# A change to a kernel

A Trainium2 kernel in raw Bass. Each change is traced through the code before it is run; then its result is given, and at the end why.

## The inputs

From the reference program:

~~~python
D_MODEL = 1024
BATCH = 1
SEQ = 256
DEPTH = 2
CHUNK = 64
Q_BLOCK = 128
HEAD_DIM = 64
EPS = 1e-6
ROPE_THETA = 500000.0
ROPE_DIMS = HEAD_DIM // 4
A_HEADS = 4
A_VDIM = 2 * HEAD_DIM
B_HEADS = 8
B_LEFT_CHUNKS = 8
B_BAND = (B_LEFT_CHUNKS + 1) * CHUNK
REL_CLIP = 128
C_HEADS = 8
BRANCH_WIDTH = 512
N_BRANCH = 3
PEER_HEADS = 8
N_KEYS = 128
N_EXPERTS = N_KEYS * N_KEYS
PEER_QDIM = 256
PEER_HALF = PEER_QDIM // 2
PEER_TOPK = 16
PEER_TOKEN_BLOCK = 128
A_QK_W = A_HEADS * 2 * HEAD_DIM
A_V_W = A_HEADS * A_VDIM
B_W = B_HEADS * HEAD_DIM
C_W = C_HEADS * HEAD_DIM
GATE_W = N_BRANCH * D_MODEL
SPLIT_SIZES = (A_QK_W, A_QK_W, A_V_W, B_W, B_W, B_W, C_W, C_W, C_W, GATE_W)
SPLIT_POINTS = tuple(int(v) for v in np.cumsum(SPLIT_SIZES)[:-1])
IN_COLS = sum(SPLIT_SIZES)
kernel_name = 'hybrid_diff_band_stickbreak_peer'
_drawn_inputs = setup_inputs
def setup_inputs(seed: int = 0) -> dict:
    key = jax.random.key(seed)
    ks = jax.random.split(key, 20)
    nrm = lambda k, shape, sc: jax.random.normal(k, shape, jnp.float32) * sc
    gain = lambda k, shape: 1.0 + 0.02 * jax.random.normal(k, shape, jnp.float32)
    return {
        'x': nrm(ks[0], (BATCH, SEQ, D_MODEL), 1.0),
        'norm1_g': gain(ks[1], (DEPTH, D_MODEL)),
        'w_in': nrm(ks[2], (DEPTH, D_MODEL, IN_COLS), D_MODEL ** -0.5),
        'a_qnorm_g': gain(ks[3], (DEPTH, HEAD_DIM)),
        'a_knorm_g': gain(ks[4], (DEPTH, HEAD_DIM)),
        'lam_q1': nrm(ks[5], (DEPTH, HEAD_DIM), 0.1),
        'lam_k1': nrm(ks[6], (DEPTH, HEAD_DIM), 0.1),
        'lam_q2': nrm(ks[7], (DEPTH, HEAD_DIM), 0.1),
        'lam_k2': nrm(ks[8], (DEPTH, HEAD_DIM), 0.1),
        'a_subln_g': gain(ks[9], (DEPTH, A_VDIM)),
        'b_qnorm_g': gain(ks[10], (DEPTH, HEAD_DIM)),
        'b_knorm_g': gain(ks[11], (DEPTH, HEAD_DIM)),
        'b_rel_bias': nrm(ks[12], (DEPTH, B_HEADS, 2 * REL_CLIP + 1), 0.1),
        'w_branch': nrm(ks[13], (DEPTH, N_BRANCH, BRANCH_WIDTH, D_MODEL), BRANCH_WIDTH ** -0.5),
        'w_out': nrm(ks[14], (DEPTH, D_MODEL, D_MODEL), D_MODEL ** -0.5),
        'norm2_g': gain(ks[15], (DEPTH, D_MODEL)),
        'peer_wq': nrm(ks[16], (DEPTH, D_MODEL, PEER_HEADS * PEER_QDIM), D_MODEL ** -0.5),
        'peer_subkeys': nrm(ks[17], (DEPTH, 2, PEER_HEADS, N_KEYS, PEER_HALF), PEER_HALF ** -0.5),
        'peer_u': nrm(ks[18], (DEPTH, N_EXPERTS, D_MODEL), D_MODEL ** -0.5),
        'peer_v': nrm(ks[19], (DEPTH, N_EXPERTS, D_MODEL), PEER_HEADS ** -0.5),
    }
def setup_inputs(seed=0):
    import zlib
    import numpy as np
    out = dict(_drawn_inputs(seed))
    spreads = {}
    factors = {'b_qnorm_g': 4.161, 'b_knorm_g': 4.197}
    for name, (base, spread) in spreads.items():
        noise = np.random.default_rng([zlib.crc32(name.encode()), seed]).standard_normal(out[name].shape)
        drawn = base * np.exp(spread * noise) if base else spread * noise
        out[name] = __import__('jax').numpy.asarray(drawn.astype(out[name].dtype))
    for name, factor in factors.items():
        out[name] = (out[name] * factor).astype(out[name].dtype)
    return out
~~~

## The kernel

This version passes the check below. Parts that the changes do not touch are left out, as marked.

~~~python
import math
from contextlib import ExitStack
import numpy as np
import concourse.bass as bass
from concourse import mybir
D, T, LAYERS = 1024, 256, 2
P = 128
TT = T // P
KC = D // P
HD = 64
A_HEADS, B_HEADS, C_HEADS = 4, 8, 8
PEER_HEADS, KEYS, TOPK = 8, 128, 16
REL = 128
SLOTS, SLOT = 4, 1024
N_QKV, N_GATE, N_BR, N_OUT, N_WQ = 36, 24, 12, 8, 16
N_STREAM = N_QKV + N_GATE + N_BR + N_OUT + N_WQ
PAIRS = KEYS // 2
EARLY = 18
FILL = 8
KEPT = FILL + EARLY
LATE = PAIRS - KEPT
N_EARLY = 2 * EARLY
N_LAYER = N_STREAM + 4 * PAIRS
N_HI = N_LAYER - 2 * FILL
N_DVE = N_HI - N_EARLY
N_V = N_STREAM + 4 * LATE
ROUNDS = N_LAYER // SLOTS
N_USED = 27 + 12 + 6 + 8
UP_ORDER = (2, 1, 0)
GROUP = 8
FILL_AT, FILL_TAKEN = (3, 7), 7
EPS = 1e-6
SCALE = HD ** -0.5
NEG = -1e30
C_N1, C_N2, C_SUB, C_LAMI, C_OML, C_COS, C_SIN = 0, 8, 16, 17, 18, 19, 35
C_GAIN, C_LAM = 51, 307
N_PAR = 563
TOK, VV, QKT, GATE, YT, MRG, BIAS, SCR = 0, 6144, 9216, 15360, 21504, 24576, 26624, 28672
ROPE, LAMW, PAR, MASKS = MRG, MRG + 256, SCR + 3072, SCR + 3072 + 608
SRING, PTR, YSQ, YAN, UPT = 0, 1536, 2560, 3584, 4608
PQT, SSB, CAND, EQ, TOPV, TOPI, TOPF, BV, BP, PAB, PABF, BEST_D = (
# ... lines 42 to 44 left out
    def __init__(self, sem, per_layer, start=0):
        self.sem, self.per_layer, self.start = sem, per_layer, start
    def at(self, layer, n):
        return layer * self.per_layer + (self.start + n)
class Count:
    def __init__(self):
        self.n = 0
    def one(self, ins):
        self.n += 1
def build(nc, x_in, stream, w_u, w_v, subk, params, bias_in, out):
    F = mybir.dt.float32
    FR = mybir.dt.float32r
    U32 = mybir.dt.uint32
    BF = mybir.dt.bfloat16
    ALU = mybir.AluOpType
    ACT = mybir.ActivationFunctionType
    AX = mybir.AxisListType
    ctx = ExitStack()
    with ctx:
        def sb(name, shape, dt=F):
            return ctx.enter_context(nc.sbuf_tensor(name, shape, dt))
        def sem(name):
            return ctx.enter_context(nc.semaphore(name))
        def overlay(*tensors):
            with ExitStack() as region:
                return [region.enter_context(nc.sbuf_tensor(n, shape, dt)) for n, shape, dt in tensors]
# ... lines 71 to 76 left out
        rstd = sb("rstd", [P, 2])
# ... lines 78 to 93 left out
        w_lo = sb("w_lo", [P, SLOTS, SLOT], FR)
# ... lines 95 to 106 left out
        ps = ctx.enter_context(nc.psum_tensor("ps", [P, 8, 512], F))
        def view(off, *shape):
            n = int(np.prod(shape))
            v = arena[:, off:off + n]
            names = "abcd"[:len(shape)]
            if len(shape) == 1:
                return v
            spec = f"p ({' '.join(names)}) -> p {' '.join(names)}"
            return v.rearrange(spec, **dict(zip(names, shape)))
# ... lines 116 to 121 left out
        xs = view(MRG, TT, D)
# ... lines 123 to 128 left out
        ce = view(YT, 6, 512)
# ... lines 130 to 148 left out
        G = view(0, KEYS, T)
        htmp = view(TOK, 4, 512)
        par = view(PAR, N_PAR)
        strict, below, ones = (view(MASKS + P * k, P) for k in range(3))
# ... lines 153 to 169 left out
        masks_ready = Signal(sem("masks_ready"), 1)
# ... lines 171 to 178 left out
        rstd_ready = Signal(sem("rstd_ready"), 4)
        xs_ready = Signal(sem("xs_ready"), 4)
        normT_mm = Signal(sem("normT_mm"), 8)
        gained = Signal(sem("gained"), 8)
        hT_hi_ready = Signal(sem("hT_hi_ready"), 8)
        hT_ready = Signal(sem("hT_ready"), 8)
        proj_mm = Signal(sem("proj_mm"), 48)
        proj_ev = Signal(sem("proj_ev"), 48)
        sq_ready = Signal(sem("sq_ready"), 8)
        ss_ready = Signal(sem("ss_ready"), 8)
        qkrs_ready = Signal(sem("qkrs_ready"), 8)
        qk_normed = Signal(sem("qk_normed"), 8)
        logs_ready = Signal(sem("logs_ready"), 2)
        keep_ready = Signal(sem("keep_ready"), 2)
        later_mm = Signal(sem("later_mm"), 6)
        loga_ready = Signal(sem("loga_ready"), 6)
        a_exp = Signal(sem("a_exp"), 6)
        a_ready = Signal(sem("a_ready"), 6)
        cout_mm = Signal(sem("cout_mm"), 2)
        yc_ready = Signal(sem("yc_ready"), 2)
        score_mm = Signal(sem("score_mm"), 16)
        smax_ready = Signal(sem("smax_ready"), 16)
        exp_ready = Signal(sem("exp_ready"), 16)
        prob_ready = Signal(sem("prob_ready"), 16)
        probT_mm = Signal(sem("probT_mm"), 16)
        probT_ready = Signal(sem("probT_ready"), 16)
# ... lines 205 to 237 left out
        dve_chain, act_chain, pool_chain = sem("dve_chain"), sem("act_chain"), sem("pool_chain")
        dve_loop = sem("dve_loop")
        seen_sp, seen_dve, seen_pool, seen_pe = sem("seen_sp"), sem("seen_dve"), sem("seen_pool"), sem("seen_pe")
        stored = sem("stored")
        M_CT, M_G0, M_CZ, M_G4, M_ABT, M_G8 = 18, 22, 26, 32, 36, 44
        def proj_bank(m):
            if m >= M_G8:
                return (1, 1, 0, 1)[m - M_G8]
            return m % 8 if m < 18 else (m - 18) % 4
        def gate_m(g):
            return (M_G0, M_G4, M_G8)[g // 4] + g % 4
# ... lines 249 to 263 left out
        SCORE_BANK = (2, 6)
        GATE_STEPS = (0, 1, 2, 3, 7, 8, 11, 12)
        def by_head(i):
            return (i % 8) // 4, i % 4
        def c_heads(c):
            if c < 2:
                return 1, c, [c + 2 * j for j in range(4)]
            par_, g = (c - 2) % 2, (c - 2) // 2
            return 0, par_, [par_ + 4 * g, par_ + 4 * g + 2]
# ... lines 273 to 276 left out
            def load(layer, n, slot, source, signal=w_ready):
                sp.wait_ge(signal.sem, signal.at(layer, n))
                sp.sem_inc(seen_sp, 1)
                sp.dma_start(raw[:, slot, :], source).then_inc(w_loaded[slot].sem, 16)
# ... lines 281 to 286 left out
                def load_u(j, n, slot, signal=w_ready):
                    load(layer, n, slot, w_u[bass.ds(layer * KEYS + j, 1), :, :].rearrange("a p n -> p (a n)"), signal)
                def load_v(j, n, slot):
                    load(layer, n, slot, w_v[bass.ds(layer, 1), :, bass.ds(j, 1), :].rearrange(
                        "a p b n -> p (a b n)"))
# ... lines 292 to 319 left out
        def _(pool):
            own = Count()
            def fill(t, value):
                own.one(nc.gpsimd.memset(t, value).then_inc(pool_chain, 1))
            fill(ident[:], 0.0)
            fill(blockmask[:], 0.0)
            fill(half_neg[:], -0.5)
            pool.wait_ge(pool_chain, own.n)
            own.one(nc.gpsimd.affine_select(out=ident[:], in_=ident[:], compare_op=ALU.not_equal, fill=1.0,
                                              base=0, pattern=[[-1, P]], channel_multiplier=1).then_inc(pool_chain, 1))
            own.one(nc.gpsimd.memset(blockmask[0:64, P + 64:2 * P], NEG).then_inc(pool_chain, 1))
            own.one(nc.gpsimd.iota(iota[:], pattern=[[1, P]], base=0, channel_multiplier=0,
                                     allow_small_or_imprecise_dtypes=True).then_inc(pool_chain, 1))
# ... lines 333 to 339 left out
            with pool.Fori(0, LAYERS) as layer:
                pool.wait_ge(layer_done.sem, layer_done.at(layer, 0))
                pool.sem_inc(seen_pool, 1)
                def inverse_root(dst, src, count, wait_for, n, ready):
                    pool.wait_ge(wait_for.sem, wait_for.at(layer, n))
                    pool.sem_inc(seen_pool, 1)
                    own.one(nc.gpsimd.tensor_scalar(dst, src, 1.0 / count, EPS, ALU.mult, ALU.add).then_inc(pool_chain, 1))
                    pool.wait_ge(pool_chain, own.n)
                    nc.gpsimd.tensor_tensor(dst, dst, half_neg[:, 0:dst.shape[-1]], ALU.pow
                                            ).then_inc(ready.sem, 1)
                for t in range(TT):
                    inverse_root(rstd[:, t:t + 1], ssq[:, t:t + 1], D, squared, t + 1, rstd_ready)
                for mask in (ones, strict, below):
                    own.one(nc.gpsimd.memset(mask, 1.0).then_inc(pool_chain, 1))
                pool.wait_ge(pool_chain, own.n)
                own.one(nc.gpsimd.affine_select(out=strict, in_=strict, compare_op=ALU.is_gt, fill=0.0, base=0,
                                                pattern=[[1, P]], channel_multiplier=-1).then_inc(pool_chain, 1))
                nc.gpsimd.affine_select(out=below, in_=below, compare_op=ALU.is_gt, fill=0.0, base=0,
                                        pattern=[[-1, P]], channel_multiplier=1).then_inc(masks_ready.sem, 1)
                pool.wait_ge(bias_loaded.sem, bias_loaded.at(layer, 16))
                pool.sem_inc(seen_pool, 1)
                nc.gpsimd.tensor_tensor(bias[:], bias[:],
                                        blockmask[:].unsqueeze(1).broadcast_to([P, B_HEADS, 2 * P]),
                                        ALU.add).then_inc(bias_ready.sem, 1)
                for i in range(8):
                    inverse_root(qk_rs[:, i, :], qk_ss[:, i, :], HD, ss_ready, i + 1, qkrs_ready)
                for t in range(TT):
                    inverse_root(ya_rs[:, t, :], ya_ss[:, t, :], P, ya_ssr, t + 1, ya_rsr)
                for t in range(TT):
                    inverse_root(rstd[:, t:t + 1], ssq[:, t:t + 1], D, squared, TT + t + 1, rstd_ready)
                own.one(nc.gpsimd.memset(G[:, 2 * LATE:2 * (LATE + FILL), :], 1.0).then_inc(pool_chain, 1))
                with pool.Fori(0, N_EARLY // SLOTS) as r:
                    for i in range(SLOTS):
                        pool.wait_ge(hi_ready.sem, hi_ready.at(layer, r * SLOTS + (N_STREAM + i + 1)))
                        pool.sem_inc(seen_pool, 1)
                        nc.gpsimd.tensor_tensor(w_lo[:, i, :], raw[:, i, :], w_hi[:, i, :].bitcast(F), ALU.subtract
                                                ).then_inc(early_ready.sem, 1)
                pool.wait_ge(early_mm.sem, early_mm.at(layer, EARLY - 1))
                pool.sem_inc(seen_pool, 1)
# ... lines 379 to 381 left out
                with pool.Fori(0, FILL // 2) as it:
                    for k in range(2):
                        for b in range(8):
# ... lines 385 to 389 left out
                            if b == FILL_TAKEN:
# ... lines 391 to 395 left out
                                nc.gpsimd.tensor_tensor(pair, pair, fill_h[:, k, :].rearrange("p (a b) -> p a b", a=2),
                                                        ALU.mult).then_inc(fill_used.sem, 1)
                                pool.wait_ge(fill_used.sem, fill_used.at(layer, it * 2 + (k + 1)))
                                pool.sem_inc(seen_pool, 1)
# ... lines 400 to 403 left out
        def _(pe):
# ... lines 405 to 407 left out
            def product(out_, left, right, start, stop, group=False):
                mm(out_, left[0], right[0], start=start, stop=False, skip_group_check=group)
                mm(out_, left[0], right[1], start=False, stop=False, skip_group_check=group)
                return mm(out_, left[1], right[0], start=False, stop=stop, skip_group_check=group)
            pe.wait_ge(constants, 1)
            def transposes(dst, src, count):
                for q in range(count):
                    last = nc.tensor.transpose(dst[:, q * P:(q + 1) * P], src[:, q * P:(q + 1) * P], ident[:])
                return last
            with pe.Fori(0, LAYERS) as layer:
                def norm_transposes(which):
                    for n in range(4):
                        t, half = n // 2, n % 2
                        if half == 0:
                            pe.wait_ge(xs_ready.sem, xs_ready.at(layer, 2 * which + t + 1))
                        transposes(ps[:, n, :], xs[:, t, half * 512:(half + 1) * 512], 4
                                   ).then_inc(normT_mm.sem, 1)
                def by_token(lhs, bank, n0, signal, first_wait, lhs_wait=lambda k: None):
                    for k in range(4):
                        pe.wait_ge(w_ready.sem, w_ready.at(layer, n0 + k + 1))
# ... lines 428 to 440 left out
                def by_feature(bank, n0, signal, parts=(0, 1)):
                    for c2 in parts:
                        pe.wait_ge(w_ready.sem, w_ready.at(layer, n0 + c2 + 1))
                        for kc in range(KC):
                            last = product(ps[:, bank, c2 * T:(c2 + 1) * T],
                                           [w[:, (n0 + c2) % SLOTS, kc * P:(kc + 1) * P] for w in (w_hi, w_lo)],
                                           [h[:, kc, :] for h in (hT_hi, hT_lo)], start=(kc == 0), stop=(kc == KC - 1))
                        last.then_inc((w_used if c2 == 0 else signal).sem, 1)
# ... lines 449 to 451 left out
                    def bank_free(t):
                        if 2 * cb + t >= 8:
                            pe.wait_ge(proj_ev.sem, proj_ev.at(layer, 2 * cb + t - 7))
                    by_token((hT_hi, hT_lo), lambda t: proj_bank(2 * cb + t), 4 * cb, proj_mm, bank_free)
                def feature_tile(m, ten, t):
                    transposes(ps[:, proj_bank(m), :], tok[:, ten, t, :], 4).then_inc(proj_mm.sem, 1)
# ... lines 458 to 460 left out
                def gate_tiles(g0):
                    for g in range(g0, g0 + 4):
                        pe.wait_ge(proj_ev.sem, proj_ev.at(layer, gate_m(g) - 3))
                        by_feature(proj_bank(gate_m(g)), N_QKV + 2 * g, proj_mm)
# ... lines 465 to 504 left out
                def score(i):
                    t, ch = by_head(i)
                    q_, k_ = (0, 1) if i < 8 else (2, 3)
                    for c in range(2):
                        rows = slice(64 * c, 64 * c + 64)
                        last = mm(ps[:, SCORE_BANK[i % 2] + c, 0:(t + 1) * P],
                                  qkT[rows, q_, ch, t * P:(t + 1) * P], qkT[rows, k_, ch, 0:(t + 1) * P],
                                  start=True, stop=True)
                    last.then_inc(score_mm.sem, 1)
                def prob_transposes(i):
                    t, _ = by_head(i)
                    pe.wait_ge(prob_ready.sem, prob_ready.at(layer, i + 1))
                    if i >= 2:
                        pe.wait_ge(probT_ready.sem, probT_ready.at(layer, i - 1))
                    elif i == 0:
                        pe.wait_ge(yc_ready.sem, yc_ready.at(layer, 2))
                    for c in range(1 if i < 8 else 2):
                        last = transposes(ps[:, 4 + i % 2, c * (t + 1) * P:(c + 1) * (t + 1) * P],
                                          sring[:, i % 3, c, :], t + 1)
                    last.then_inc(probT_mm.sem, 1)
# ... lines 525 to 646 left out
                def hidden(p, k, slot, n):
                    pe.wait_ge(gelu_ready.sem, gelu_ready.at(layer, p - 1))
                    for e in range(2):
                        pe.wait_ge(w_ready.sem, w_ready.at(layer, n + (e + 1)))
                        for kc in range(KC):
                            last = product(ps[:, k, e * T:(e + 1) * T],
                                           [w[:, slot + e, kc * P:(kc + 1) * P] for w in (w_hi, w_lo)],
                                           [h[:, kc, :] for h in (hT_hi, hT_lo)], start=(kc == 0), stop=(kc == KC - 1))
                    last.then_inc(h_mm.sem, 1)
                def expert_out(p, k, slot, n, final=False):
                    pe.wait_ge(wgt_ready.sem, wgt_ready.at(layer, p + 1))
                    for e in range(2):
                        pe.wait_ge(w_ready.sem, w_ready.at(layer, n + (e + 1)))
                        for t in range(TT):
                            for half in range(2):
                                last = product(ps[:, 4 + 2 * t + half, :],
                                               [w[:, k, e * T + t * P:e * T + (t + 1) * P] for w in (wgt_hi, wgt_lo)],
                                               [w[:, slot + e, half * 512:(half + 1) * 512] for w in (w_hi, w_lo)],
                                               start=False, stop=(final and e == 1), group=True)
                    last.then_inc(v_mm.sem, 1)
                def u_and_v(p, k):
                    hidden(p + 1, 1 - k, 2, p * 4 + (N_STREAM + 2))
                    expert_out(p, k, 0, p * 4 + (N_STREAM + 4))
# ... lines 670 to 682 left out
        def _(act):
# ... lines 684 to 689 left out
            with act.Fori(0, LAYERS) as layer:
                def load_small():
                    act.wait_ge(wgt_ready.sem, wgt_ready.at(layer, 0))
                    act.dma_start(par[:], params[bass.ds(layer, 1), :, :].rearrange("a p n -> p (a n)")
                                  ).then_inc(par_loaded.sem, 16)
                    act.dma_start(bias[:].rearrange("p a b -> p (a b)"),
                                  bias_in[bass.ds(layer, 1), :, :].rearrange("a p n -> p (a n)")
                                  ).then_inc(bias_loaded.sem, 16)
                def split(n):
                    if n < SLOTS:
                        act.wait_ge(v_mm.sem, v_mm.at(layer, n // 2 - 1))
                    else:
                        sig, count = used(n - SLOTS)
                        act.wait_ge(sig.sem, sig.at(layer, count))
                    w = w_loaded[n % SLOTS]
                    act.wait_ge(w.sem, w.at(layer, 16 * (n // SLOTS + 1)))
                    f(w_hi[:, n % SLOTS, :], raw[:, n % SLOTS, :], ACT.Copy).then_inc(hi_ready.sem, 1)
                def square_sums(done, n):
                    for t in range(TT):
                        act.wait_ge(done.sem, done.at(layer, n + t))
                        f(nsq[:, t, :], x[:, t, :], ACT.Square, accum_out=ssq[:, t:t + 1]
                          ).then_inc(squared.sem, 1)
                def hT_his(which):
                    for n in range(4):
                        t, half = n // 2, n % 2
                        act.wait_ge(gained.sem, gained.at(layer, 4 * which + n + 1))
                        f(hT_hi[:, 4 * half:4 * half + 4, t * P:(t + 1) * P],
                          htmp[:, n, :].rearrange("p (a b) -> p a b", a=4), ACT.Copy).then_inc(hT_hi_ready.sem, 1)
                load_small()
                for n in range(SLOTS):
                    split(n)
                square_sums(layer_done, -1)
                hT_his(0)
                act.wait_ge(lam_sum.sem, lam_sum.at(layer, 1))
                f(lam[:, 2:4], lam[:, 0:2], ACT.Exp).then_inc(lam_exp.sem, 1)
                normed = {0: 0, 1: 1, 3: 2, 4: 3}
                where = {0: tok[:, 0], 1: tok[:, 1], 2: vals[:, 0], 3: tok[:, 2], 4: tok[:, 3],
                         5: vals[:, 1], 6: tok[:, 4], 7: tok[:, 5], 8: vals[:, 2]}
                for m in range(18):
                    cb, t = m // 2, m % 2
                    if t == 0:
                        for k in range(4):
                            split(4 * cb + k + SLOTS)
                    act.wait_ge(proj_mm.sem, proj_mm.at(layer, m + 1))
                    if cb in normed:
                        f(sq[:, 2 * normed[cb] + t, :], ps[:, proj_bank(m), :], ACT.Square
                          ).then_inc(sq_ready.sem, 1)
                    f(where[cb][:, t, :], ps[:, proj_bank(m), :], ACT.Copy).then_inc(proj_ev.sem, 1)
                def take_feature_tile(m, ten, t):
                    act.wait_ge(proj_mm.sem, proj_mm.at(layer, m + 1))
                    f(qkT[:, ten, :, t * P:(t + 1) * P], ps[:, proj_bank(m), :].rearrange("p (a b) -> p a b", a=4),
                      ACT.Copy).then_inc(proj_ev.sem, 1)
                def take_gate(g):
                    act.wait_ge(proj_mm.sem, proj_mm.at(layer, gate_m(g) + 1))
                    f(gates[:, 2 * g:2 * g + 2, :], ps[:, proj_bank(gate_m(g)), :].rearrange(
                        "p (a b) -> p a b", a=2), ACT.Copy).then_inc(proj_ev.sem, 1)
                def take_gates(g0):
                    for g in range(g0, g0 + 4):
                        for k in range(2):
                            split(N_QKV + 2 * g + k + SLOTS)
                        take_gate(g)
# ... lines 751 to 753 left out
                for c in range(6):
                    act.wait_ge(proj_mm.sem, proj_mm.at(layer, M_CZ + c + 1))
                    own.one(f(ce[:, c, :], ps[:, proj_bank(M_CZ + c), :], ACT.Abs, scale=SCALE).then_inc(act_chain, 1))
                    f(cz[:, c, :], ps[:, proj_bank(M_CZ + c), :], ACT.Copy, scale=SCALE
                      ).then_inc(proj_ev.sem, 1)
                following = iter(range(N_QKV + 8 + SLOTS, N_QKV + 16 + SLOTS))
                act.wait_ge(act_chain, own.n)
                for i in range(2):
                    own.one(f(ce[:, 3 * i:3 * i + 3, :], ce[:, 3 * i:3 * i + 3, :], ACT.Exp, scale=-1.0).then_inc(act_chain, 1))
                    split(next(following))
                for i in range(2):
# ... lines 765 to 779 left out
                for o in range(2):
                    act.wait_ge(cout_mm.sem, cout_mm.at(layer, o + 1))
                    f(yT[:, 2, 2 * o:2 * o + 2, :], ps[:, 4 + o, :].rearrange("p (a b) -> p a b", a=2),
                      ACT.Copy).then_inc(yc_ready.sem, 1)
                def take_probT(i):
                    t, _ = by_head(i)
                    n = (1 if i < 8 else 2) * (t + 1) * P
                    act.wait_ge(probT_mm.sem, probT_mm.at(layer, i + 1))
                    if i >= 2:
                        act.wait_ge(mix_mm.sem, mix_mm.at(layer, i - 1))
                    f(ptr[:, i % 2, 0:n], ps[:, 4 + i % 2, 0:n], ACT.Copy).then_inc(probT_ready.sem, 1)
                def take_yb(t):
                    act.wait_ge(mix_mm.sem, mix_mm.at(layer, 12 + 4 * t))
                    f(yT[:, 1, :, t * P:(t + 1) * P], ps[:, t, :].rearrange("p (a b) -> p a b", a=4), ACT.Copy
                      ).then_inc(yb_ready.sem, 1)
# ... lines 795 to 813 left out
                act.dma_start(subT[:].rearrange("p a b -> p (a b)"),
                              subk[bass.ds(layer, 1), :, :].rearrange("a p n -> p (a n)")
                              ).then_inc(subk_loaded.sem, 16)
                take_probT(15)
                take_yb(1)
                act.wait_ge(proj_ev.sem, proj_ev.at(layer, 48))
                for b in UP_ORDER:
                    f(gates[:, 8 * b:8 * b + 8, :], gates[:, 8 * b:8 * b + 8, :], ACT.Sigmoid
                      ).then_inc(gate_ready.sem, 1)
                for n in range(N_STREAM - N_WQ - N_OUT - N_BR, N_STREAM - N_WQ):
                    split(n + SLOTS)
                square_sums(x_mid, 3)
                hT_his(1)
                def split_e(slot, rnd, sig, count):
                    act.wait_ge(sig.sem, sig.at(layer, count))
                    act.wait_ge(w_loaded[slot].sem, w_loaded[slot].at(layer, rnd * 16 + 16))
                    f(w_hi[:, slot, :], raw[:, slot, :], ACT.Copy).then_inc(hi_ready.sem, 1)
                for n in range(N_WQ // 2):
                    if n < 6:
                        for k in range(2):
                            split(N_STREAM - N_WQ + 2 * n + k + SLOTS)
                    if n == 7:
                        for e in range(2):
                            split_e(e, N_STREAM // SLOTS, *used(N_STREAM - SLOTS + e))
                    act.wait_ge(pq_mm.sem, pq_mm.at(layer, n + 1))
                    f(pqT[:, 2 * n:2 * n + 2, :], ps[:, 4 + n % 4, :].rearrange("p (a b) -> p a b", a=2),
                      ACT.Copy).then_inc(pq_ready.sem, 1)
                for n in range(8):
                    act.wait_ge(s_mm.sem, s_mm.at(layer, n + 1))
                    f(scores[:, n // 4, (n % 4) * 4:(n % 4) * 4 + 4, :],
                      ps[:, n, :].rearrange("p (a b) -> p a b", a=4), ACT.Copy).then_inc(s_ready.sem, 1)
                def early_pair(q, k, rnd, first=False):
                    for e in range(2):
                        sig, count = used(N_STREAM - 2 + e) if first else (early_mm, q)
                        split_e(2 * (1 - k) + e, rnd, sig, count)
                    act.wait_ge(early_mm.sem, early_mm.at(layer, q + 1))
                    at = KEYS - N_EARLY
                    f(G[:, at:at + 2, :] if first else G[:, bass.ds(q * 2 + at, 2), :],
                      ps[:, 2 + k, :].rearrange("p (a b) -> p a b", a=2), ACT.Gelu).then_inc(early_gelu.sem, 1)
                def early_pairs(q0, count):
                    with act.Fori(0, count // 2) as r:
                        for k in range(2):
                            early_pair(r * 2 + (q0 + k), 1 - k, r + (N_STREAM // SLOTS + (q0 + k + 1) // 2))
                def exponents(t):
                    act.wait_ge(best_ready.sem, best_ready.at(layer, t + 1))
                    f(bd[:, t, :], bd[:, t, :], ACT.Exp).then_inc(best_exp.sem, 1)
# ... lines 860 to 867 left out
                for t in range(TT):
                    act.wait_ge(rtT_mm.sem, rtT_mm.at(layer, t + 1))
                    f(route[:, :, t * P:(t + 1) * P], ps[:, t, 0:3 * P].rearrange("p (a b) -> p a b", a=3),
                      ACT.Copy).then_inc(route_ready.sem, 1)
                with act.Fori(0, FILL // 2) as it:
                    for k in range(2):
                        for b in range(8):
# ... lines 875 to 879 left out
                            f(G[:, 0:2 * LATE, bass.ds(it * 64 + (32 * k + 4 * b), 4)], tokens[:, 0:2 * LATE, :],
                              ACT.Copy).then_inc(g_ready.sem, 1)
                            if b == FILL_TAKEN:
                                act.wait_ge(fill_mm.sem, fill_mm.at(layer, it * 2 + (k + 1)))
                                act.wait_ge(fill_used.sem, fill_used.at(layer, it * 2 + (k - 1)))
                                f(fill_h[:, k, :], ps[:, 2 + k, :], ACT.Gelu).then_inc(fill_gelu.sem, 1)
                FIRST = (N_STREAM + N_EARLY + 2 * FILL) // SLOTS
                def experts(p, k, first=False):
                    rnd = p + FIRST
                    for e in range(2):
                        sig, count = (fill_mm, FILL) if first else (h_mm, p + 1)
                        split_e(2 + e, rnd, sig, count)
                    act.wait_ge(h_mm.sem, h_mm.at(layer, p + 1))
                    act.wait_ge(wgt_ready.sem, wgt_ready.at(layer, p - 1))
                    f(act_h[:, k, :], ps[:, k, :], ACT.Gelu).then_inc(gelu_ready.sem, 1)
                    for e in range(2):
                        sig, count = (h_mm, 1) if first else (v_mm, p)
                        split_e(e, rnd + 1, sig, count)
# ... lines 898 to 916 left out
        def _(dve):
            v = nc.vector
            own = Count()
            for s in (wgt_ready, layer_done, w_ready):
                dve.sem_inc(s.sem, s.start)
            dve.wait_ge(x_loaded, 16)
            dve.wait_ge(constants, 1)
            with dve.Fori(0, LAYERS) as layer:
                def split(n):
                    for i in n:
                        dve.wait_ge(hi_ready.sem, hi_ready.at(layer, i + 1))
                        v.tensor_tensor(w_lo[:, i % SLOTS, :], raw[:, i % SLOTS, :],
                                        w_hi[:, i % SLOTS, :].bitcast(F), ALU.subtract).then_inc(w_ready.sem, 1)
                def norm(which):
                    for t in range(TT):
                        dve.wait_ge(rstd_ready.sem, rstd_ready.at(layer, 2 * which + t + 1))
                        v.tensor_scalar(xs[:, t, :], x[:, t, :], rstd[:, t:t + 1], None, ALU.mult
                                        ).then_inc(xs_ready.sem, 1)
                    if which == 0:
                        split((2, 3))
                    for n in range(4):
                        t, half = n // 2, n % 2
                        dve.wait_ge(normT_mm.sem, normT_mm.at(layer, 4 * which + n + 1))
                        gain = par[:, (C_N1, C_N2)[which] + 4 * half:(C_N1, C_N2)[which] + 4 * half + 4]
                        v.tensor_tensor(htmp[:, n, :].rearrange("p (a b) -> p a b", a=4),
                                        ps[:, n, :].rearrange("p (a b) -> p a b", a=4),
                                        gain.unsqueeze(2).broadcast_to([P, 4, P]), ALU.mult).then_inc(gained.sem, 1)
                    for n in range(4):
                        t, half = n // 2, n % 2
                        hi, lo = (h[:, 4 * half:4 * half + 4, t * P:(t + 1) * P] for h in (hT_hi, hT_lo))
                        dve.wait_ge(gained.sem, gained.at(layer, 4 * which + n + 1))
                        dve.wait_ge(hT_hi_ready.sem, hT_hi_ready.at(layer, 4 * which + n + 1))
                        v.tensor_tensor(lo, htmp[:, n, :].rearrange("p (a b) -> p a b", a=4), hi.bitcast(F),
                                        ALU.subtract).then_inc(hT_ready.sem, 1)
# ... lines 951 to 955 left out
                own.one(v.tensor_tensor(lam_w[:], par[:, C_LAM:C_LAM + 128].rearrange("p (a b) -> p a b", a=2),
                                        par[:, C_LAM + 128:C_LAM + 256].rearrange("p (a b) -> p a b", a=2),
                                        ALU.mult).then_inc(dve_chain, 1))
                dve.wait_ge(dve_chain, own.n)
                v.tensor_reduce(lam[:, 0:2], lam_w[:], AX.X, ALU.add).then_inc(lam_sum.sem, 1)
                dve.wait_ge(lam_exp.sem, lam_exp.at(layer, 1))
                own.one(v.tensor_tensor(lam[:, 4:5], lam[:, 2:3], lam[:, 3:4], ALU.subtract).then_inc(dve_chain, 1))
                dve.wait_ge(dve_chain, own.n)
                own.one(v.tensor_scalar(lam[:, 5:6], lam[:, 4:5], par[:, C_LAMI:C_LAMI + 1], -1.0,
                                        ALU.add, ALU.mult).then_inc(dve_chain, 1))
                def head_sums(i):
                    dve.wait_ge(sq_ready.sem, sq_ready.at(layer, i + 1))
                    v.tensor_reduce(qk_ss[:, i, :], sq[:, i, :].rearrange("p (h d) -> p h d", h=8), AX.X, ALU.add
                                    ).then_inc(ss_ready.sem, 1)
                evacuated = [1, 2, 3, 4, 7, 8, 9, 10]
                def head_norm(i):
# ... lines 972 to 974 left out
                    dve.wait_ge(proj_ev.sem, proj_ev.at(layer, evacuated[i]))
                    own.one(v.tensor_tensor(z, z, qk_rs[:, i, :].unsqueeze(2).broadcast_to([P, 8, HD]), ALU.mult).then_inc(dve_chain, 1))
                    dve.wait_ge(dve_chain, own.n)
                    gain = par[:, C_GAIN + HD * ten:C_GAIN + HD * (ten + 1)]
                    last = v.tensor_tensor(z, z, gain.unsqueeze(1).broadcast_to([P, 8, HD]), ALU.mult)
                    if ten < 2:
# ... lines 981 to 986 left out
                        for j, col in enumerate((C_COS, C_SIN)):
                            tab = par[:, col + 8 * t:col + 8 * t + 8]
                            own.one(v.tensor_tensor(rope_t[:, j, :, :].rearrange("p h (a d) -> p h a d", a=2), pair,
                                                      tab.unsqueeze(1).unsqueeze(1).broadcast_to([P, 8, 2, 8]),
                                                      ALU.mult).then_inc(dve_chain, 1))
                        dve.wait_ge(dve_chain, own.n)
                        v.tensor_tensor(z[:, :, 0:8], rope_t[:, 0, :, 0:8], rope_t[:, 1, :, 8:16], ALU.subtract)
# ... lines 994 to 1003 left out
                            summed += 1
                    if cb == 6:
                        head_norm(7)
                for n in range(N_QKV, N_QKV + 8, 2):
                    split((n + SLOTS, n + 1 + SLOTS))
                following = iter(range(N_QKV + 8 + SLOTS, N_QKV + 16 + SLOTS))
                for _ in range(2):
                    split((next(following),))
                for i in range(2):
                    part = slice(3 * i, 3 * i + 3)
                    dve.wait_ge(logs_ready.sem, logs_ready.at(layer, i + 1))
                    if i == 0:
                        dve.wait_ge(masks_ready.sem, masks_ready.at(layer, 1))
                        dve.sem_inc(seen_dve, 1)
                    flat = ce[:, part, :].rearrange("p a b -> p (a b)")
                    zflat = cz[:, part, :].rearrange("p a b -> p (a b)")
                    own.one(v.scalar_tensor_tensor(out=flat, in0=positive[i][:].rearrange("p a b -> p (a b)"), scalar=-1.0,
                                                     in1=flat, op0=ALU.mult, op1=ALU.subtract).then_inc(dve_chain, 1))
                    split((next(following),))
                    dve.wait_ge(dve_chain, own.n)
                    own.one(v.tensor_tensor(zflat, zflat, flat, ALU.add).then_inc(dve_chain, 1))
                    dve.wait_ge(dve_chain, own.n)
                    if i == 0:
                        blocks = ce[:, 0:2, :].rearrange("p a (h q) -> p (a h) q", q=P)
                        v.tensor_tensor(blocks, blocks, strict.unsqueeze(1).broadcast_to([P, 8, P]), ALU.mult)
                        blocks = ce[:, 2, :].rearrange("p (h q) -> p h q", q=T)[:, :, 0:P]
                        last = v.tensor_tensor(blocks, blocks, strict.unsqueeze(1).broadcast_to([P, 2, P]),
                                               ALU.mult)
                    else:
                        blocks = ce[:, 3:6, :].rearrange("p a (h q) -> p (a h) q", q=T)[:, :, 0:P]
                        last = v.tensor_tensor(blocks, blocks, strict.unsqueeze(1).broadcast_to([P, 6, P]),
                                               ALU.mult)
                    last.then_inc(keep_ready.sem, 1)
                dve.wait_ge(dve_chain, own.n)
                split(following)
                for c in range(6):
                    dve.wait_ge(later_mm.sem, later_mm.at(layer, c + 1))
                    v.tensor_tensor(cz[:, c, :], cz[:, c, :], ps[:, 4 + c % 2, :], ALU.add
                                    ).then_inc(loga_ready.sem, 1)
                for c in range(6):
                    dve.wait_ge(a_exp.sem, a_exp.at(layer, c + 1))
                    n = P if c < 2 else T
                    blocks = cz[:, c, :].rearrange("p (h q) -> p h q", q=n)[:, :, 0:P]
                    v.tensor_tensor(blocks, blocks, strict.unsqueeze(1).broadcast_to([P, 512 // n, P]), ALU.mult
                                    ).then_inc(a_ready.sem, 1)
                dve.wait_ge(bias_ready.sem, bias_ready.at(layer, 1))
                dve.sem_inc(seen_dve, 1)
                def score_max(i):
                    t, ch = by_head(i)
                    n, off = (t + 1) * P, (1 - t) * P
                    s = sring[:, i % 3, :, 0:n]
                    if i >= 3:
# ... lines 1056 to 1059 left out
                    own.one(v.scalar_tensor_tensor(out=s, in0=ps[:, SCORE_BANK[i % 2]:SCORE_BANK[i % 2] + 2, 0:n],
                                                     scalar=SCALE, in1=add, op0=ALU.mult, op1=ALU.add).then_inc(dve_chain, 1))
                    dve.wait_ge(dve_chain, own.n)
                    v.tensor_reduce(nmax[:, i, :], s, AX.X, ALU.max, negate=True).then_inc(smax_ready.sem, 1)
                def probabilities(i):
# ... lines 1065 to 1069 left out
                    if i < 8:
                        own.one(v.tensor_scalar(rinv[:, i, 1:2], rinv[:, i, 1:2], lam[:, 5:6], None, ALU.mult).then_inc(dve_chain, 1))
                        own.one(v.tensor_scalar(s[0], s[0], rinv[:, i, 0:1], None, ALU.mult).then_inc(dve_chain, 1))
                        dve.wait_ge(dve_chain, own.n)
                        last = v.scalar_tensor_tensor(out=s[0], in0=s[1], scalar=rinv[:, i, 1:2], in1=s[0],
# ... lines 1075 to 1079 left out
                def ya_sums(t):
                    dve.wait_ge(ya_sq.sem, ya_sq.at(layer, t + 1))
                    v.tensor_reduce(ya_ss[:, t, :], ysq[:, t, :].rearrange("p (h d) -> p h d", h=4), AX.X, ALU.add
                                    ).then_inc(ya_ssr.sem, 1)
                def ya_norm(t):
                    dve.wait_ge(ya_rsr.sem, ya_rsr.at(layer, t + 1))
                    v.tensor_tensor(yan[:, t, :].rearrange("p (h d) -> p h d", h=4),
                                    ps[:, t, :].rearrange("p (h d) -> p h d", h=4),
                                    ya_rs[:, t, :].unsqueeze(2).broadcast_to([P, 4, P]), ALU.mult
                                    ).then_inc(ya_normed.sem, 1)
# ... lines 1090 to 1133 left out
                def add_out(n):
                    c, t = n // 2, n % 2
                    dve.wait_ge(wout_mm.sem, wout_mm.at(layer, n + 1))
                    v.tensor_tensor(x[:, t, c * 512:(c + 1) * 512], x[:, t, c * 512:(c + 1) * 512],
                                    ps[:, 4 + n, :], ALU.add).then_inc(x_mid.sem, 1)
# ... lines 1139 to 1200 left out
                def weights(t):
                    dve.wait_ge(best_exp.sem, best_exp.at(layer, t + 1))
                    if t:
                        dve.wait_ge(rt_ready.sem, rt_ready.at(layer, t))
                    own.one(v.tensor_reduce(gsum[:], bd[:, t, :].rearrange("p (h k) -> p h k", h=8), AX.X, ALU.add).then_inc(dve_chain, 1))
                    dve.wait_ge(dve_chain, own.n)
                    own.one(v.reciprocal(ginv[:], gsum[:]).then_inc(dve_chain, 1))
                    dve.wait_ge(dve_chain, own.n)
                    v.tensor_tensor(rt_tok[:, t, 2, :].rearrange("p (h k) -> p h k", h=8),
                                    bd[:, t, :].rearrange("p (h k) -> p h k", h=8),
                                    ginv[:].unsqueeze(2).broadcast_to([P, 8, 16]), ALU.mult
                                    ).then_inc(rt_ready.sem, 1)
# ... lines 1213 to 1248 left out
                def split_e(n, slot):
                    dve.wait_ge(hi_ready.sem, hi_ready.at(layer, n + (N_EARLY + 1)))
                    v.tensor_tensor(w_lo[:, slot, :], raw[:, slot, :], w_hi[:, slot, :].bitcast(F), ALU.subtract
                                    ).then_inc(w_ready.sem, 1)
                def weigh(p, k, at):
                    dve.wait_ge(gelu_ready.sem, gelu_ready.at(layer, p + 1))
                    a = act_h[:, k, :].rearrange("p (a b) -> p a b", a=2)
                    v.tensor_tensor(a, a, G[:, at, :], ALU.mult).then_inc(dve_loop, 1)
                    dve.wait_ge(dve_loop, 1)
                    dve.sem_inc(seen_dve, 1)
                    dve.wait_ge(v_mm.sem, v_mm.at(layer, p - 1))
                    v.tensor_copy(wgt_hi[:, k, :], act_h[:, k, :]).then_inc(dve_loop, 1)
                    dve.wait_ge(dve_loop, 2)
                    dve.sem_clear(dve_loop)
                    v.tensor_tensor(wgt_lo[:, k, :], act_h[:, k, :], wgt_hi[:, k, :].bitcast(F), ALU.subtract
                                    ).then_inc(wgt_ready.sem, 1)
                def experts(p, k, at):
                    for e in range(2):
                        split_e(p * 4 + (N_STREAM + 2 + e), 2 + e)
                    weigh(p, k, at)
                    for e in range(2):
                        split_e(p * 4 + (N_STREAM + 4 + e), e)
# ... lines 1271 to 1305 left out
def kernel(x, norm1_g, w_in, a_qnorm_g, a_knorm_g, lam_q1, lam_k1, lam_q2, lam_k2, a_subln_g, b_qnorm_g,
# ... lines 1307 to 1309 left out
    L = LAYERS
    f32 = np.float32
    def arr(a):
        return np.asarray(a)
    def chunk_pairs(w, blocks):
        return w.reshape(L, 4, 2, P, blocks, 512).transpose(0, 4, 1, 3, 2, 5).reshape(L, 4 * blocks, P, SLOT)
    def columns(w):
        n = w.shape[-1] // P
        return w.reshape(L, KC, P, n, P).transpose(0, 3, 2, 1, 4).reshape(L, n, P, SLOT)
# ... lines 1319 to 1329 left out
    def everywhere(a):
        return np.broadcast_to(a[:, None, :], (L, P, a.shape[-1]))
# ... lines 1332 to 1335 left out
    def table(a):
        return np.broadcast_to(a.astype(f32).reshape(TT, P, 8).transpose(1, 0, 2).reshape(1, P, 16), (L, P, 16))
# ... lines 1338 to 1353 left out
    args = [nc.dram_tensor(k, a.shape, mybir.dt.from_np(a.dtype), kind="ExternalInput").ap()
            for k, a in arrays.items()]
    out = nc.dram_tensor("out_0", (P, TT, D), mybir.dt.float32, kind="ExternalOutput").ap()
# ... lines 1357 to 1360 left out
~~~

## The check

Each version is built for the chip and then run in the instruction-level simulator with its race detector on. The run must end, and the outputs must be finite and agree with the reference within bounds. A version can fail by a data race, a semaphore race, a deadlock, NaN or inf, wrong values, a read of memory that it has not written, or a refusal by the build. The simulator fills memory that was never written with NaN and refuses most reads of bytes that still belong to an earlier tile. The race detector takes semaphore waits and drains, with what follows from them, as order. Queue order serves between TensorE's matmuls and transposes, except in the row-tile case below; on another engine it does not order a compute instruction's write after an earlier compute instruction's read, whatever the distance. It also counts as data races, when nothing orders them, two engines on one PSUM bank and 32-partition quadrant, reads included; two matmuls from different row tiles of one tiling mode into one bank and quadrant; and two Pool instructions in which different Q7 cores both read or both write the same 16 partitions, the cores being counted from each operand's start partition. A wait on an engine's compute instruction covers its earlier compute instructions. Most reads of SBUF or PSUM bytes last written under another tensor's name are refused, padding included.

## Change 1, to the kernel above

~~~diff
--- before.py
+++ after.py
@@ -933,7 +933,7 @@
                         v.tensor_scalar(xs[:, t, :], x[:, t, :], rstd[:, t:t + 1], None, ALU.mult
                                         ).then_inc(xs_ready.sem, 1)
                     if which == 0:
-                        split((2, 3))
+                        split((2 + t,))
                     for n in range(4):
                         t, half = n // 2, n % 2
                         dve.wait_ge(normT_mm.sem, normT_mm.at(layer, 4 * which + n + 1))
~~~

### Trace

1. The diff has one hunk. In `norm`, `split((2, 3))` becomes `split((2 + t,))`. It touches `w_lo` slots 2 and 3 (reads of `raw` and `w_hi`), the waits on `hi_ready`, and the increments of `w_ready`. No PSUM bank, shape or tensor name changes.

2. What is `t` at that line? The text is `for t in range(TT):` with a two-statement body (a wait and `v.tensor_scalar(xs[:, t, :], ...)`), and `if which == 0:` stands at the same indent as the `for`. The call therefore runs once, after the loop, not per trip. TT = 256 // 128 = 2, so the Python loop leaves `t` at 1. The call is `split((3,))`. The later `for n in range(4): t, half = n // 2, n % 2` rebinds `t` only afterwards. With `which == 1` nothing is split, as before.

3. What does `split((3,))` issue? It waits `hi_ready.at(layer, 4)` and writes `w_lo[:, 3, :]` from `raw[:, 3, :]` and `w_hi[:, 3, :]`, then adds 1 to `w_ready`. ACT's `for n in range(SLOTS): split(n)` gives four `hi_ready` increments before `square_sums`, so the wait is met. The operands are SBUF, same shapes and engine, hence legal. The removed work is the wait on `hi_ready.at(layer, 3)`, the write of `w_lo[:, 2, :]` and one `w_ready` increment.

4. Does any other instruction write `w_lo` slot 2 for stream index 2? DVE's `split` indexes `i % SLOTS`, so slot 2 is next written by i = 6. ACT's `split(6)` first waits through `used(6 - 4)`, the use count of index 2 (`used` is partly left out). Pool's writes to `w_lo[:, i, :]` wait `hi_ready` at `N_STREAM + i + 1` = 97 and up, far later. DVE's `split_e` comes in the expert phase. The lines just before the first lambda product are left out; indices 0 and 1 must be split somewhere unseen. The passing version increments once per index, so slot 2's index 2 belonged to the edited call.

5. Does PE reach index 2 with slot 2 unwritten? `by_token` with n0 = 0 waits `w_ready.at(layer, k + 1)`: 1, 2, 3, 4 for k = 0 to 3. With indices 0 and 1 split, the third increment now comes from index 3, so the k = 2 wait for 3 passes. The following matmul lines are partly left out. `product` issues `mm(out_, left[0], right[1], ...)`, and the operand pairs elsewhere are `(w_hi, w_lo)`; `by_token` receives the matching pair `(hT_hi, hT_lo)`. The low half of index 2 is thus consumed from `w_lo[:, 2, :]`. In the first layer those bytes have no earlier writer, and `w_lo` has its own `sb` allocation.

6. Could a hang come before that read? `hT` readiness is unaffected: `gained`, `hT_hi_ready` and `hT_ready` keep four increments per `norm`. The k = 0 and k = 1 waits need 1 and 2, which the unseen splits give. SP's `load` waits `w_ready.at(layer, n)`, which from the third count on becomes one split later; the splits of indices 0, 1 and 3 do not need index 4, because ACT has already converted them. So nothing printed blocks k = 2.

7. What follows the shift? PE's k = 3 wait for 4 is now met only by the split of index 4. ACT issues that after `used(0)`, which is available once k = 0 has finished, and DVE follows; the order of those DVE splits is partly left out. Each later wait is one split behind, and the shortfall of one per layer would leave some late wait without its increment, since `at` advances by `per_layer`. That is a probable hang, but much later than the first projection.

8. Is there a race at slot 2 itself? The read at k = 2 and the write for index 6 are separated by the use count, `hi_ready` 7 and DVE's wait. The data that would have preceded the read simply never exists, so no unordered pair is formed there.

9. Ranking: the read of the never-written `w_lo[:, 2, :]` in the first layer's first projection is met on every schedule and comes before the counter shortfall can stop the run. NaN would be its by-product, as the fill for such bytes. The forecast is a refusal on a read of unwritten memory, with NaN on the way as the nearest alternative and a late hang third.

Verdict before the run: it reads memory that it has not written, or goes out of bounds (chance of passing: 2 in 100).

### Result

The version read memory that it had not written, or went out of bounds.

~~~text
RuntimeError: Attempt to read data for sbuf tensor w_lo (id: 31) accessed memory that's uninitialized
~~~

## Trying a fix

Steps 2, 4 and 5 found this fault: after the loop `t` is 1, so `split((2 + t,))` never splits index 2, and the message's uninitialized `w_lo` is slot 2. A repair can make the call in both trips, as `2 + t` intends.

~~~diff
--- before.py
+++ after.py
@@ -933,6 +933,6 @@
                         v.tensor_scalar(xs[:, t, :], x[:, t, :], rstd[:, t:t + 1], None, ALU.mult
                                         ).then_inc(xs_ready.sem, 1)
-                    if which == 0:
-                        split((2 + t,))
+                        if which == 0:
+                            split((2 + t,))
                     for n in range(4):
                         t, half = n // 2, n % 2
~~~

The two trips now split indices 2 and 3 in order, so slot 2 is written before `w_ready` reaches its third count and the per-layer total is whole again. The new risk is order: the split of index 2 now precedes the second `xs` write. Its `hi_ready` wait needs only ACT splits that come before `square_sums`, so no cycle forms, and no printed wait on `w_ready` appears to rely on the second `xs` write. Chance of passing: 95 in 100.

The patched version passed the check.

The run confirms that making the call in both trips, indices 2 and 3, clears the refusal; it was not run on a chip. The patch cures the fault: both slots are written and both `w_ready` increments made. It keeps the change's `2 + t` and adds no wait. The split of index 2 now precedes the second `xs` write, so that write gives up its place ahead of both splits. Restoring `(2, 3)` after the loop would also mend it, but would undo the change.

## Why change 1 failed

The rule is the check's own: most reads of memory that was never written are refused, and a count on `w_ready` says how many splits are done, not which. Before the change the call named both indices, and DVE made the increments in index order, so a wait for 3 also meant that index 2 was written. The message names the tensor, not the reader; the k = 2 matmul of the first projection is the likely one.

A chip would be harmed, by the code alone: the low half of that weight chunk is never computed, so whatever bytes slot 2 already holds would enter the sums. Not run.

The trace in hindsight. Steps 2 and 5 decided it, and both hold: the loop variable left at 1, then a wait for 3 met by index 3 while slot 2 is unwritten.

Steps 4 to 8 rest partly on left-out lines: where indices 0 and 1 are split, the body of `by_token`, and `used`.

The result agrees with step 5's read, and it bears out step 6: no hang came before it. The late shortage of `w_ready` in step 7 stays not run; the patched version does not have it, since the lost increment is back. Step 8's claim of no race is not contradicted.

To carry over. When an edit puts a loop variable into a call, check by indentation whether the call is inside that loop. If it is not, work out the value left over, then list which slot write and which semaphore increment vanish and who reads that slot first.
